# A change to a kernel

A Trainium2 kernel in Tile. Each change is traced through the code before it is run; then its result is given, and at the end why.

## The inputs

From the reference program:

~~~python
D_MODEL = 1024
BATCH = 1
SEQ = 1024
DEPTH = 1
HEAD_DIM = 64
CONV_CH = 256
CONV_WIDTH = 31
N_Q_HEADS = 12
N_KV_HEADS = 4
Q_PER_KV = N_Q_HEADS // N_KV_HEADS
NSA_WIDTH = N_Q_HEADS * HEAD_DIM
MIX_WIDTH = CONV_CH + NSA_WIDTH
KV_WIDTH = N_KV_HEADS * HEAD_DIM
CMP_LEN = 32
CMP_STRIDE = 16
CMP_HIDDEN = 256
SEL_BLOCK = 64
SEL_TOPK = 8
WINDOW = 512
Q_BLOCK = 64
N_BRANCH = 3
FORCED_BONUS = 1000.0
D_FF = -(-8 * D_MODEL // (3 * 256)) * 256
IN_COLS = 2 * CONV_CH + NSA_WIDTH + 6 * KV_WIDTH + N_BRANCH * N_Q_HEADS
EPS = 1e-6
kernel_name = "hymba_conformer_nsa_alibi_trunk"
_drawn_inputs = setup_inputs
def setup_inputs(seed: int = 0) -> dict:
    key = jax.random.key(seed)
    ks = jax.random.split(key, 20)
    f32 = jnp.float32
    def nrm(k, shape, scale):
        return jax.random.normal(k, shape, f32) * scale
    return {
        "x": nrm(ks[0], (BATCH, SEQ, D_MODEL), 1.0),
        "attn_norm": 1.0 + nrm(ks[1], (DEPTH, D_MODEL), 0.05),
        "w_in": nrm(ks[2], (DEPTH, D_MODEL, IN_COLS), D_MODEL ** -0.5),
        "conv_w": nrm(ks[3], (DEPTH, CONV_WIDTH, CONV_CH), CONV_WIDTH ** -0.5),
        "conv_b": nrm(ks[4], (DEPTH, CONV_CH), 0.01),
        "conv_ln_g": 1.0 + nrm(ks[5], (DEPTH, CONV_CH), 0.05),
        "conv_ln_b": nrm(ks[6], (DEPTH, CONV_CH), 0.01),
        "cmp_k_pe": nrm(ks[7], (DEPTH, CMP_LEN, HEAD_DIM), 0.1),
        "cmp_k_w1": nrm(ks[8], (DEPTH, CMP_LEN, HEAD_DIM, CMP_HIDDEN), (CMP_LEN * HEAD_DIM) ** -0.5),
        "cmp_k_w2": nrm(ks[9], (DEPTH, CMP_HIDDEN, HEAD_DIM), CMP_HIDDEN ** -0.5),
        "cmp_v_pe": nrm(ks[10], (DEPTH, CMP_LEN, HEAD_DIM), 0.1),
        "cmp_v_w1": nrm(ks[11], (DEPTH, CMP_LEN, HEAD_DIM, CMP_HIDDEN), (CMP_LEN * HEAD_DIM) ** -0.5),
        "cmp_v_w2": nrm(ks[12], (DEPTH, CMP_HIDDEN, HEAD_DIM), CMP_HIDDEN ** -0.5),
        "w_out": nrm(ks[13], (DEPTH, MIX_WIDTH, D_MODEL), MIX_WIDTH ** -0.5),
        "ffn_norm": 1.0 + nrm(ks[14], (DEPTH, D_MODEL), 0.05),
        "w_gate_up": nrm(ks[15], (DEPTH, D_MODEL, 2 * D_FF), D_MODEL ** -0.5),
        "w_down": nrm(ks[16], (DEPTH, D_FF, D_MODEL), D_FF ** -0.5),
        "final_norm": 1.0 + nrm(ks[17], (D_MODEL,), 0.05),
    }
def setup_inputs(seed=0):
    import zlib
    import numpy as np
    out = dict(_drawn_inputs(seed))
    spreads = {}
    factors = {'conv_b': 8.0,
     'conv_ln_g': 2.922,
     'conv_ln_b': 21.595,
     'cmp_k_pe': 38.743,
     'cmp_v_pe': 2.899}
    for name, (base, spread) in spreads.items():
        noise = np.random.default_rng([zlib.crc32(name.encode()), seed]).standard_normal(out[name].shape)
        drawn = base * np.exp(spread * noise) if base else spread * noise
        out[name] = jnp.asarray(drawn.astype(out[name].dtype))
    for name, factor in factors.items():
        out[name] = (out[name] * factor).astype(out[name].dtype)
    return out
~~~

## The kernel

This version passes the check below. Parts that the changes do not touch are left out, as marked.

~~~python
import math
from contextlib import ExitStack
import numpy as np
import concourse.bass as bass
import concourse.tile as tile
from concourse import mybir
from concourse.masks import make_identity
from concourse._compat import with_exitstack
F32 = mybir.dt.float32
F32R = mybir.dt.float32r
AF = mybir.ActivationFunctionType
ALU = mybir.AluOpType
AX = mybir.AxisListType
PSUM = bass.MemoryType.PSUM
P = 128
T = 1024
DM = 1024
NT = T // P
KT = DM // P
CONV = 256
WIDTH = 31
HEADS = 12
GROUPS = 4
REP = HEADS // GROUPS
HD = 64
DFF = 2816
NF = DFF // P
EPS = 1e-6
SCALE = HD ** -0.5
BIG = 2.0 ** 96
BIG_C = 2.0 ** 104
CLAMP = 2.0 ** 90
FORCED = 1000.0
NEG = -1.0e30
C_Q = 2 * CONV
C_KC = C_Q + HEADS * HD
C_VC = C_KC + 256
C_KS = C_VC + 256
C_VS = C_KS + 256
C_KW = C_VS + 256
C_VW = C_KW + 256
C_G = C_VW + 256
WCH = 1096
def _slopes(n):
    def pow2(m):
        start = 2.0 ** (-8.0 / m)
        return [start ** (i + 1) for i in range(m)]
    c = 2 ** math.floor(math.log2(n))
    s = pow2(n) if c == n else pow2(c) + pow2(2 * c)[0::2][: n - c]
    return [float(v) for v in np.asarray(s, dtype=np.float32)]
SLOPES = _slopes(HEADS)
RATIO_B = 0.9
RATIO_C = 1.8
LEAD_C = 6.0
@with_exitstack
def tile_hymba(ctx: ExitStack, tc, x, attn_norm, w_in, conv_w, conv_b, conv_ln_g, conv_ln_b,
               cmp_k_pe, cmp_k_w1, cmp_k_w2, cmp_v_pe, cmp_v_w1, cmp_v_w2,
               w_out, ffn_norm, w_gate_up, w_down, final_norm, out):
    nc = tc.nc
    dve, act, pool, pe, sp = nc.vector, nc.scalar, nc.gpsimd, nc.tensor, nc.sync
    def open_pool(name, side):
        stack = ExitStack()
        return stack, stack.enter_context(tc.tile_pool(name=name, bufs=1, side=side, reuse_waits="tile"))
    cp = ctx.enter_context(tc.tile_pool(name="const", bufs=1, side="left"))
    wp = ctx.enter_context(tc.tile_pool(name="weights", bufs=3, side="left"))
    ps = ctx.enter_context(tc.tile_pool(name="psum", bufs=4, space=PSUM))
    BANKS = {"s": 2, "t": 2, "o": 2, "z": 2}
    def bank(name, tag="z"):
        return ps.tile([P, 512], F32, tag=tag, name=name, bufs=BANKS[tag])
    q_d = tc.dram_tile([2, HEADS * HD, T], F32, name="q_d")
    ks_d = tc.dram_tile([2, 256, T], F32, name="ks_d")
    kw_d = tc.dram_tile([2, 256, T], F32, name="kw_d")
    vs_d = tc.dram_tile([T, GROUPS, P], F32, name="vs_d")
    vw_d = tc.dram_tile([T, GROUPS, P], F32, name="vw_d")
    mix_d = tc.dram_tile([2, DM, T], F32, name="mix_d")
# ... lines 76 to 78 left out
    ident = cp.tile([P, P], F32, name="ident")
    make_identity(nc, ident)
    mhalf = cp.tile([P, 1], F32, name="mhalf")
    dve.memset(mhalf, -0.5)
    qsc = cp.tile([P, HEADS // 2], F32, name="qsc")
    for h in range(HEADS):
        pool.memset(qsc[(h % 2) * HD:(h % 2 + 1) * HD, h // 2:h // 2 + 1], -SCALE / SLOPES[h])
    gates = cp.tile([P, NT, 36], F32, name="gates")
    kch = cp.tile([P, 256], F32R, name="kch")
    kcl = cp.tile([P, 256], F32R, name="kcl")
    vcs = cp.tile([P, GROUPS, 2, HD], F32R, name="vcs")
    base = cp.tile([P, T + 640], F32, name="base")
    MM = 0.216
    def run(gen):
        for _ in gen:
            pass
    def weave(main, fill, ratio, lead=0.0):
        due = -lead
        for d in main:
            due += d * ratio
            while due > 0:
                d2 = next(fill, None)
                if d2 is None:
                    break
                due -= d2
    class Feed:
        def __init__(self, loads):
            self.loads, self.out, self.n = loads, [], 0
        def get(self):
            self.n += 1
            while len(self.out) < min(self.n + 1, len(self.loads)):
                self.out.append(self.loads[len(self.out)]())
            return self.out[self.n - 1]
    turn = [0, "z"]
    def acc_bank(name):
        turn[0] += 1
        return bank(name, turn[1][turn[0] % len(turn[1])])
    def load_w(parts, a, b, eng=pool):
        raw = wp.tile([P, WCH], F32, tag="raw", name="w_raw", bufs=2)
        hi = wp.tile([P, WCH], F32R, tag="whi", name="w_hi")
        lo = wp.tile([P, WCH], F32R, tag="wlo", name="w_lo")
        n = a * b
        v = raw[:, :n].rearrange("p (k c) -> p k c", k=a)
        for c, src in parts:
            sp.dma_start(v[:, :, c:c + src.shape[-1]], src.rearrange("(k p) c -> p k c", p=P))
        act.copy(hi[:, :n], raw[:, :n])
        eng.tensor_sub(lo[:, :n], raw[:, :n], hi[:, :n].bitcast(F32))
        return (hi[:, :n].rearrange("p (k c) -> p k c", k=a), lo[:, :n].rearrange("p (k c) -> p k c", k=a))
    def split(hi, lo, src):
        act.copy(hi, src)
        dve.tensor_sub(lo, src, hi.bitcast(F32))
    def norm_rows(dst, src, grow, p, tmp):
        ss = p.tile([P, 1], F32, tag="ss", name="ss", bufs=4)
        act.activation(tmp, src, AF.Square, accum_out=ss)
        rs = p.tile([P, 1], F32, tag="rs", name="rs", bufs=4)
        dve.tensor_scalar(rs, ss, 1.0 / DM, EPS, op0=ALU.mult, op1=ALU.add)
        pool.tensor_tensor(rs, rs, mhalf, op=ALU.pow)
        dve.scalar_tensor_tensor(dst, src, rs, grow, op0=ALU.mult, op1=ALU.mult)
    def transpose_tile(src, hhi, hlo, col, tag="t"):
        for jj in range(2):
            b = bank("tp", tag)
            for k in range(4):
                pe.transpose(b[:, k * P:(k + 1) * P], src[:, (jj * 4 + k) * P:(jj * 4 + k + 1) * P], ident)
            b3 = b.rearrange("p (k t) -> p k t", k=4)
            split(hhi[:, jj * 4:jj * 4 + 4, col:col + P], hlo[:, jj * 4:jj * 4 + 4, col:col + P], b3)
    p1_stack, p1 = open_pool("p1", "left")
    pa_stack, pa = open_pool("pa", "right")
    def a4(name):
        return pa.tile([P, DM], F32, tag="a4", name=name, bufs=3)
    def t3(shape, dt, name, bufs=3):
        return p1.tile(shape, dt, tag=name, name=name, bufs=bufs)
    hhi = [p.tile([P, KT, 512], F32R, name=f"hhi{h}") for h, p in enumerate((pa, p1))]
    hlo = [p.tile([P, KT, 512], F32R, name=f"hlo{h}") for h, p in enumerate((pa, p1))]
    xts = []
    for t in range(NT):
        if t < 4:
            if t % 2 == 0:
                x2 = pa.tile([P, 2, DM], F32, tag="xc", name="xt", bufs=2)
            xts.append(x2[:, t % 2, :])
        elif t < 6:
            if t % 2 == 0:
                x2 = p1.tile([P, 2, DM], F32, tag="y", name="xt")
            xts.append(x2[:, t % 2, :])
        else:
            xts.append(p1.tile([P, DM], F32, tag="cacc", name="xt", bufs=2))
        sp.dma_start(xts[t], x[0, t * P:(t + 1) * P, :])
        if t == 0:
            grow = a4("grow")
            sp.dma_start(grow, attn_norm[0].partition_broadcast(P))
    for t in range(NT):
        xt = xts[t]
        xn = a4("xn")
        norm_rows(xn, xt, grow, pa, xn)
        transpose_tile(xn, hhi[t // 4], hlo[t // 4], (t % 4) * P)
    rows = a4("rows")[:, :P]
# ... lines 174 to 182 left out
    cols = p1.tile([P, P], F32, name="cols")
    dve.tensor_copy(cols, rt[:, :P])
    cb = p1.tile([P, NT, 64], F32, name="cb")
# ... lines 186 to 190 left out
    ft = p1.tile([P, NT, 16], F32, name="ft")
# ... lines 192 to 213 left out
    def win_chunk(c0):
        return load_w([(0, w_in[0, :, c0:c0 + P])], KT, P)
    def gemm_t(o, wh, wl, hf):
        n = 0
        for k in range(KT):
            for a, b in ((wh, hhi), (wl, hhi), (wh, hlo)):
                pe.matmul(o, a[:, k, :], b[hf][:, k, :], start=n == 0, stop=n == 3 * KT - 1)
                n += 1
                yield MM
    def project_d(feed, dst, row, halves, scaled=False):
        wh, wl = feed.get()
        for hf in halves:
            o = acc_bank("zo")
            yield from gemm_t(o, wh, wl, hf)
            zh = p1.tile([P, 512], F32R, tag="zh", name="zh", bufs=2)
            zl = p1.tile([P, 512], F32R, tag="zl", name="zl", bufs=2)
            if scaled:
                sc = qsc[:, row // P:row // P + 1]
                act.mul(zh, o, sc)
                dve.scalar_tensor_tensor(zl, o, sc, zh.bitcast(F32), op0=ALU.mult, op1=ALU.subtract)
            else:
                split(zh, zl, o)
            for i, z in ((0, zh), (1, zl)):
                sp.dma_start(dst[i, row:row + P, hf * 512:(hf + 1) * 512], z.bitcast(F32))
    def compress_in(c0, pe_col):
        xh = pa.tile([P, 8, GROUPS, 68], F32R, tag="xc", name="xh", bufs=2)
        xl = pa.tile([P, 8, GROUPS, 68], F32R, tag="xc", name="xl", bufs=2)
        for X in (xh, xl):
            pool.memset(X[:, :, :, 64:68].bitcast(F32), 0.0)
        for s in range(2):
            split(xh[:, :, 0, 64 + s], xl[:, :, 0, 64 + s], cols[:, pe_col + 8 * s:pe_col + 8 * s + 8])
        ws = [win_chunk(c0 + m * P) for m in range(2)]
        for hf in range(2):
            for m in range(2):
                wh, wl = ws[m]
                o = acc_bank("zc")
                run(gemm_t(o, wh, wl, hf))
                for g2 in range(2):
                    for l2 in range(2):
                        src = o[g2 * 64:(g2 + 1) * 64, :].rearrange("p (c j l) -> p j c l", j=8, l=2)[:, :, :, l2]
                        sl = slice(l2 * 64, (l2 + 1) * 64)
                        dh = xh[sl, :, m * 2 + g2, hf * 32:hf * 32 + 32]
                        dl = xl[sl, :, m * 2 + g2, hf * 32:hf * 32 + 32]
                        split(dh, dl, src)
        return xh, xl
    def compress(xh, xl, w1, w2):
        w1f = w1[0].rearrange("l d h -> (l d) h")
        hs = [bank("h0"), bank("h1")]
        n = 0
        for jc in range(4):
            wh, wl = load_w([(0, w1f[jc * 512:(jc + 1) * 512, :])], 4, 256, dve)
            for j4 in range(4):
                j, s = (jc * 4 + j4) % 8, jc // 2
                for a, b in ((wh, xh), (wl, xh), (wh, xl)):
                    for ht in range(2):
                        pe.matmul(hs[ht][:, :264], a[:, j4, ht * P:(ht + 1) * P], b[:, j, :, s:s + 66],
                                  start=n < 2, stop=n >= 94)
                        n += 1
        ah = pa.tile([P, 2, 256], F32R, tag="ah", name="ah")
        al = pa.tile([P, 2, 256], F32R, tag="al", name="al")
        for ht in range(2):
            bc = pa.tile([P, 1], F32, tag="bc", name="bc", bufs=2)
            dve.tensor_copy(bc, hs[ht][:, 64:65])
            af = pa.tile([P, 256], F32, tag="af", name="af")
            act.activation(af.rearrange("p (g n) -> p g n", g=GROUPS),
                           hs[ht][:, :264].rearrange("p (g n) -> p g n", g=GROUPS)[:, :, 0:64],
                           AF.Silu, bias=bc)
            split(ah[:, ht, :], al[:, ht, :], af)
        w2r = pa.tile([P, 2, HD], F32, tag="w2r", name="w2r")
        sp.dma_start(w2r, w2[0].rearrange("(t p) d -> p t d", p=P))
        w2h = pa.tile([P, 2, P], F32R, tag="w2h", name="w2h")
        w2l = pa.tile([P, 2, P], F32R, tag="w2l", name="w2l")
        for c in range(2):
            split(w2h[:, :, c * HD:(c + 1) * HD], w2l[:, :, c * HD:(c + 1) * HD], w2r)
        return ah, al, w2h, w2l
    def compress_k(ah, al, w2h, w2l):
        o = bank("kc", "o")
        n = 0
        for ht in range(2):
            for a, b in ((w2h, ah), (w2l, ah), (w2h, al)):
                pe.matmul(o[:, :256], a[:, ht, :], b[:, ht, :], start=n == 0, stop=n == 5)
                n += 1
        split(kch, kcl, o[:, :256])
    def compress_v(ah, al, w2h, w2l):
        o = bank("vc", "o")
        dup = pa.tile([P, 2, 2, GROUPS, 2, 64], F32R, tag="xc", name="dup", bufs=2)
        dh, dl = dup[:, 0], dup[:, 1]
        for c in range(2):
            for d, a in ((dh, ah), (dl, al)):
                dve.tensor_copy(d[:, :, :, c, :], a.bitcast(F32).rearrange("p t (g n) -> p t g n", g=GROUPS))
        for g in range(GROUPS):
            n = 0
            for ht in range(2):
                for a, b in ((dh, w2h), (dh, w2l), (dl, w2h)):
                    pe.matmul(o[:, g * HD:(g + 1) * HD], a[:, ht, g, :, :], b[:, ht, 0:HD],
                              start=n == 0, stop=n == 5)
                    n += 1
        o3 = o[:, :256].rearrange("p (g d) -> p g d", g=GROUPS)
        split(vcs[:, :, 0, :], vcs[:, :, 1, :], o3)
    def value_loads(c0, g0):
        return [lambda kh=kh: load_w([(0, w_in[0, kh * 512:(kh + 1) * 512, c0:c0 + 256]),
                                      (256, w_in[0, kh * 512:(kh + 1) * 512, C_G + g0:C_G + g0 + 18])], 4, 274)
                for kh in range(2)]
    def values(feed, g0, dst, hf):
        ws = [feed.get(), feed.get()]
        for t in range(hf * 4, hf * 4 + 4):
            o = acc_bank("vo")
            n = 0
            tt = slice((t % 4) * P, (t % 4 + 1) * P)
            for k in range(KT):
                wh, wl = ws[k // 4]
                for a, b in ((hhi, wh), (hhi, wl), (hlo, wh)):
                    pe.matmul(o[:, :274], a[hf][:, k, tt], b[:, k % 4, :], start=n == 0, stop=n == 3 * KT - 1)
                    n += 1
                    yield 0.117
            vv = p1.tile([P, GROUPS, 2, HD], F32R, tag="vv", name="vv", bufs=2)
            split(vv[:, :, 0, :], vv[:, :, 1, :], o[:, :256].rearrange("p (g d) -> p g d", g=GROUPS))
            gt = gates[:, t, g0:g0 + 18]
            act.activation(gt, o[:, 256:274], AF.Exp, scale=-1.0)
            dve.tensor_scalar(gt, gt, 1.0, None, op0=ALU.add)
            dve.reciprocal(gt, gt)
            sp.dma_start(dst[t * P:(t + 1) * P, :, :], vv.bitcast(F32).rearrange("p g s d -> p g (s d)"))
    def conv_in():
        y = p1.tile([P, 2, 30 + T], F32, tag="y", name="y")
        pool.memset(y[:, :, 0:30], 0.0)
        for ct in range(2):
            wvh, wvl = win_chunk(CONV + ct * P)
            wuh, wul = win_chunk(ct * P)
            for hf in range(2):
                ov, ou = acc_bank("cv"), acc_bank("cu")
                run(gemm_t(ov, wvh, wvl, hf))
                run(gemm_t(ou, wuh, wul, hf))
                sg = p1.tile([P, 512], F32, tag="zh", name="sg", bufs=2)
                act.activation(sg, ov, AF.Sigmoid)
                dve.tensor_mul(y[:, ct, 30 + hf * 512:30 + (hf + 1) * 512], ou, sg)
        return y
    def conv_tile(y, ct):
        ac = p1.tile([P, T], F32, tag="cacc", name="cacc", bufs=2)
        dve.tensor_scalar(ac, y[:, ct, 0:T], cols[:, ct:ct + 1], cols[:, 62 + ct:63 + ct], op0=ALU.mult, op1=ALU.add)
        for w in range(1, WIDTH):
            dve.scalar_tensor_tensor(ac, y[:, ct, w:w + T], cols[:, 2 * w + ct:2 * w + ct + 1], ac,
                                     op0=ALU.mult, op1=ALU.add)
        return ac
    def conv_norm(accs):
        for hf in range(2):
            ob = [bank("c0", "s"), bank("c1", "s")]
            for q4 in range(4):
                t = hf * 4 + q4
                b = bank("cl", "t")
                for ct in range(2):
                    pe.transpose(b[:, ct * P:(ct + 1) * P], accs[ct][:, t * P:(t + 1) * P], ident)
                st = p1.tile([P, 6], F32, tag="st", name="st", bufs=2)
                dve.bn_stats(st, b[:, :256])
                mv = p1.tile([P, 2], F32, tag="mv", name="mv", bufs=2)
                dve.bn_aggr(mv, st)
                rs = p1.tile([P, 1], F32, tag="crs", name="crs", bufs=4)
                dve.tensor_scalar(rs, mv[:, 1:2], EPS, None, op0=ALU.add)
                pool.tensor_tensor(rs, rs, mhalf, op=ALU.pow)
                cn = p1.tile([P, 256], F32, tag="cn", name="cn", bufs=2)
                dve.tensor_scalar(cn, b[:, :256], mv[:, 0:1], rs, op0=ALU.subtract, op1=ALU.mult)
                for ct in range(2):
                    pe.transpose(ob[ct][:, q4 * P:(q4 + 1) * P], cn[:, ct * P:(ct + 1) * P], ident)
            for ct in range(2):
                cf = p1.tile([P, 512], F32, tag="cf", name="cf")
                act.activation(cf, ob[ct], AF.Silu, scale=cols[:, 64 + ct:65 + ct], bias=cols[:, 66 + ct:67 + ct])
                zh = p1.tile([P, 512], F32R, tag="zh", name="mh", bufs=2)
                zl = p1.tile([P, 512], F32R, tag="zl", name="ml", bufs=2)
                split(zh, zl, cf)
                for i, z in ((0, zh), (1, zl)):
                    sp.dma_start(mix_d[i, ct * P:(ct + 1) * P, hf * 512:(hf + 1) * 512], z.bitcast(F32))
    def cmp_stage(g, qt):
        i0 = qt * 2
        qc = t3([P, REP, 256], F32R, "qc", 2)
        for w in range(2):
# ... lines 388 to 400 left out
        m = p1.tile([P, 6], F32, tag="cm", name="cm", bufs=3)
# ... lines 402 to 406 left out
        l = p1.tile([P, 6], F32, tag="cl", name="cl", bufs=3)
# ... lines 408 to 416 left out
        pct = t3([P, 3, 2, P], F32R, "pct", 2)
# ... lines 418 to 429 left out
        im = p1.tile([P, 2, 64], F32, tag="im", name="im", bufs=2)
        pool.tensor_tensor(im, s4[:, :, 0, :], s4[:, :, 1, :], op=ALU.add)
        pool.tensor_tensor(im, im, s4[:, :, 2, :], op=ALU.add)
        ib = p1.tile([P, 2, 16], F32, tag="ib", name="ib", bufs=2)
# ... lines 434 to 437 left out
        us = p1.tile([P, 2, 16], F32, tag="us", name="us", bufs=2)
        for il in range(2):
            mx = p1.tile([P, 8], F32, tag="mx", name="mx", bufs=2)
            dve.max(mx, ib[:, il, :])
            dve.match_replace(us[:, il, :], mx, ib[:, il, :], 4.0 * NEG)
        dve.tensor_tensor(us, us, ib, op=ALU.is_equal)
        ut = bank("ut", "t")
        for il in range(2):
            pe.transpose(ut[0:16, il * P:(il + 1) * P], us[:, il, :], ident)
        bt = p1.tile([16, 256], F32, tag="bt", name="bt", bufs=2)
        yield 0.22
        act.mul(bt, ut[0:16, :256], BIG)
        sp.dma_start(bias_d[g, :, (qt - 2) * 256:(qt - 1) * 256], bt)
    def attention(hf, p, bufs, extra, ratio):
        ns = 4 * (hf + 1)
        nw = T if hf else 512
        kb = 80 if hf else 64
        steps = [(g, il, br) for g in range(GROUPS) for il in range(4) for br in (1, 0)]
        kt, vt, q2s, pcts, prs, accs = {}, {}, {}, {}, {}, {}
        def size(st):
            i = hf * 4 + st[1]
            return i + 1 if st[2] == 0 else min(i + 1, 5)
        def load(st):
            g, il, br = st
            i = hf * 4 + il
            if il == 0:
                src = (ks_d, kw_d)[br]
                kk = p.tile([P, 2, ns * P], F32R, tag=f"k{br}", name="kt", bufs=bufs["k"])
                kf = kk.bitcast(F32)
                sl = src[:, g * 64:(g + 1) * 64, :ns * P]
                sp.dma_start(kf[0:64, 0, :], sl[0])
                sp.dma_start(kf[64:128, 0, :], sl[0])
                sp.dma_start(kf[0:64, 1, :], sl[1])
                if br == 1:
                    sp.dma_start(kf[64:128, 1, :], sl[1])
                elif hf:
                    sp.dma_start(kf[64:80, 1, :], hot_d)
                kt[g, br] = kk
                vv = p.tile([P, ns, P], F32R, tag=f"v{br}", name="vt", bufs=bufs["v"])
                sp.dma_start(vv.bitcast(F32), (vs_d, vw_d)[br][:ns * P, g, :].rearrange("(k p) d -> p k d", p=P))
                vt[g, br] = vv
            if br == 1:
                cols_i = slice(i * P, (i + 1) * P)
                q2 = p.tile([P, 2, REP, P], F32R, tag="q", name="q2", bufs=bufs["q"])
                qf = q2.bitcast(F32)
                qs = [q_d[w, g * 192:(g + 1) * 192, cols_i].rearrange("(r d) t -> d r t", d=HD) for w in range(2)]
                sp.dma_start(qf[0:64, 0], qs[0])
                sp.dma_start(qf[64:128, 0], qs[1])
                sp.dma_start(qf[0:64, 1], qs[0])
                if hf:
                    for r in range(REP):
                        sp.dma_start(qf[64:80, 1, r, :], bias_d[g, :, il * P:(il + 1) * P])
                q2s[g, il] = q2
                pct = p.tile([P, REP * P], F32R, tag="pct2", name="pct", bufs=bufs["q"] - 1)
                sp.dma_start(pct.bitcast(F32), pc_d[g, i // 2, :, (i % 2) * REP * P:(i % 2 + 1) * REP * P])
                pcts[g, il] = pct
        def scores(st, r):
            g, il, br = st
            if r == 0:
                load(st)
            i = hf * 4 + il
            nk = size(st)
            k0 = i + 1 - nk
            n = nk * P
            cut = {5: 384, 7: 384}.get(nk, 512)
            edges = [0, n] if n <= 512 else [0, cut, n]
            t0 = T - n if (br == 0 or nk < 5) else T
            if r == 0:
                prs[st] = [p.tile([P, REP], F32, tag="l3", name="l3", bufs=6)]
            l3 = prs[st][0]
            q2, kk_ = q2s[g, il], kt[g, br]
            pr = p.tile([P, nw], F32, tag="pr", name="pr", bufs=bufs["pr"])
            m = 3.0e38
            dur = 0.0
            for a, e in zip(edges, edges[1:]):
                s = bank("s", "s")
                sv = s[:, :e - a]
                kk = slice(k0 * P + a, k0 * P + e)
                pe.matmul(sv, q2[:, 0, r, :], kk_[:, 0, kk], start=True, stop=False)
                if br == 0:
                    pe.matmul(sv, q2[0:kb, 1, r, :], kk_[0:kb, 1, kk], start=False, stop=True)
                else:
                    pe.matmul(sv, q2[:, 0, r, :], kk_[:, 1, kk], start=False, stop=True)
                dur += 2 * max(0.107, (e - a) / 2400.0)
                mn = p.tile([P, 1], F32, tag="m", name="m", bufs=8)
                dve.tensor_tensor_reduce(pr[:, a:e], sv, base[:, t0 + a:t0 + e], SLOPES[g * REP + r], m,
                                         ALU.add, ALU.min, mn)
                m = mn
            act.activation(pr[:, :n], pr[:, :n], AF.Exp, bias=m, scale=-1.0, accum_out=l3[:, r:r + 1])
            prs[st].append(pr)
            if r == REP - 1:
                cf = p.tile([P, REP], F32, tag="cf", name="cf", bufs=6)
                dve.tensor_scalar(l3, l3, 1e-30, None, op0=ALU.max)
                gv = gates[:, i, g * 9:(g + 1) * 9].rearrange("p (r b) -> p r b", b=3)[:, :, 1 + br]
                dve.reciprocal(l3, l3)
                dve.tensor_tensor(cf, gv, l3, op=ALU.mult)
                for r2 in range(REP):
                    x_ = prs[st][1 + r2][:, :n]
                    pool.tensor_tensor(x_, x_, cf[:, r2:r2 + 1].to_broadcast([P, n]), op=ALU.mult)
            return dur
        def transposed(st, kk):
            pt = bank("pt", "t")
            for r in range(REP):
                pe.transpose(pt[:, r * P:(r + 1) * P], prs[st][1 + r][:, kk * P:(kk + 1) * P], ident)
            ph = p.tile([P, REP * P], F32R, tag="ph", name="ph", bufs=bufs["ph"])
            pl = p.tile([P, REP * P], F32R, tag="pl", name="pl", bufs=bufs["ph"])
            split(ph, pl, pt[:, :384])
            return ph, pl
        def product(st, kk, ph, pl):
            g, il, br = st
            i = hf * 4 + il
            nk = size(st)
            dur = 0.32
            if br == 1 and kk == 0:
                accs[g, il] = bank("o", "o")
                pe.matmul(accs[g, il][:, :384], vcs[:, g], pcts[g, il], start=True, stop=False)
                dur += 0.16
            o = accs[g, il]
            v = vt[g, br][:, i + 1 - nk + kk, :]
            last = br == 0 and kk == nk - 1
            pe.matmul(o[:, :384], v, ph, start=False, stop=False)
            pe.matmul(o[:, :384], v, pl, start=False, stop=last)
            if last:
                ou = p.tile([P, 384], F32, tag="ou", name="ou", bufs=2)
                act.copy(ou[64:128, :], o[64:128, :384])
                dve.tensor_tensor(ou[0:64, :], o[0:64, :384], ou[64:128, :], op=ALU.add)
                oh = p.tile([P, 384], F32R, tag="oh", name="oh")
                act.copy(oh[0:64, :], ou[0:64, :])
                pool.tensor_sub(oh[64:128, :], ou[0:64, :], oh[0:64, :].bitcast(F32))
                r0 = CONV + g * 192
                for w in range(2):
                    sp.dma_start(mix_d[w, r0:r0 + 192, i * P:(i + 1) * P].rearrange("(r d) t -> d r t", d=HD),
                                 oh[w * 64:(w + 1) * 64, :].bitcast(F32).rearrange("d (r t) -> d r t", r=REP))
            return dur
        LEAD, LAG = 7.0, 2
        room = bufs["pr"] // REP
        cost = [size(st) * 0.97 * (1 + ratio) for st in steps]
        asked = 0
        pend = []
        for n in range(-1, len(steps)):
            want, ahead = n + 2, 0.0
            while want < len(steps) and want - max(n, 0) < room and ahead < LEAD:
                ahead += cost[want - 1]
                want += 1
            want = min(want, len(steps))
            todo = [(st, r) for st in steps[asked:want] for r in range(REP)]
            asked = max(asked, want)
# ... lines 585 to 587 left out
            for k in range(m):
                if n >= 0:
# ... lines 590 to 592 left out
                    if len(pend) > LAG:
                        yield product(*pend.pop(0))
                while done * m < total * (k + 1):
                    yield scores(*todo[done])
                    done += 1
            for fn in extra.get(n, ()):
                d = fn()
                if d:
                    yield d
        for a in pend:
            yield product(*a)
    xk = compress_in(C_KC, 68)
    y = conv_in()
    accs = [conv_tile(y, 0), conv_tile(y, 1)]
    compress_k(*compress(*xk, cmp_k_w1, cmp_k_w2))
    def q_load(m):
        return lambda: win_chunk(C_Q + m * P)
    def kv_loads():
        return [lambda c=c, m=m: win_chunk(c + m * P) for m in range(2) for c in (C_KW, C_KS)]
    def kv_project(feed, hf):
        for m in range(2):
            for dst in (kw_d, ks_d):
                yield from project_d(feed, dst, m * P, (hf,))
    feed = Feed([q_load(m) for m in range(6)])
# ... lines 617 to 619 left out
    feed = Feed(value_loads(C_VS, 0) + value_loads(C_VW, 18))
    run(values(feed, 0, vs_d, 0))
    run(values(feed, 18, vw_d, 0))
    conv_norm(accs)
    for g in range(GROUPS):
        for qt in range(2):
            run(cmp_stage(g, qt))
    compress_v(*compress(*xv, cmp_v_w1, cmp_v_w2))
    run(kv_project(Feed(kv_loads()), 0))
    pa_stack.close()
    pb_stack, pb = open_pool("pb", "right")
    turn[1] = "z"
    def fill_b():
        feed = Feed([q_load(m) for m in range(6)] + value_loads(C_VS, 0) + value_loads(C_VW, 18) + kv_loads())
        for m in range(6):
            yield from project_d(feed, q_d, m * P, (1,), True)
        yield from values(feed, 0, vs_d, 1)
        yield from values(feed, 18, vw_d, 1)
        ready.append(True)
        yield from kv_project(feed, 1)
    ready = []
    fill = fill_b()
    def flush():
        while not ready:
            next(fill)
    stages = [cmp_stage(g, qt) for g in range(GROUPS) for qt in (2, 3)]
    extra = {}
    CMP0, GAP = 16, 2
    def part(s):
        def go():
            flush()
            return next(s, None)
        return go
    def rest(s):
        def go():
            next(s, None)
            return sum(s, 0.0)
        return go
    for k, s in enumerate(stages):
        at = CMP0 + k * GAP
        extra.setdefault(min(at, 31), []).append(part(s))
        extra.setdefault(min(at + 4, 31), []).append(rest(s))
    BUFS_B = dict(k=2, v=1, q=3, pr=9, ph=3)
    with tc.manual_schedule(engines={mybir.EngineType.PE}):
        for _ in range(24):
            next(fill)
        weave(attention(0, pb, BUFS_B, extra, RATIO_B), fill, RATIO_B)
        run(fill)
    p1_stack.close()
    pb_stack.close()
    pc_stack, pc = open_pool("pc", "right")
    p3_stack, p3 = open_pool("p3", "left")
    def out_loads():
        return [lambda kq=kq, ch=ch, c=c: load_w(
            [(0, w_out[0, (kq * 4 + 2 * c) * P:(kq * 4 + 2 * c + 2) * P, ch * 512:(ch + 1) * 512])], 2, 512)
            for kq in range(2) for ch in range(2) for c in range(2)]
    def ffn_loads(fp):
        return ([lambda c=c: load_w([(0, w_gate_up[0, :, c:c + P])], KT, P)
                 for f in (2 * fp, 2 * fp + 1) for c in (f * P, DFF + f * P)]
                + [lambda f=f: load_w([(0, w_down[0, f * P:(f + 1) * P, :])], 1, DM) for f in (2 * fp, 2 * fp + 1)])
    def out_proj(feed, hf, x1, tags, p):
        for t in range(4):
            sp.dma_start(x1[t], x[0, (hf * 4 + t) * P:(hf * 4 + t + 1) * P, :])
        for kq in range(2):
            mix = [p.tile([P, 4, 512], F32R, tag="act", name="mix", bufs=2) for _ in range(2)]
            for w in range(2):
                sp.dma_start(mix[w].bitcast(F32),
                             mix_d[w, kq * 512:(kq + 1) * 512, hf * 512:(hf + 1) * 512].rearrange("(k p) t -> p k t", p=P))
            for ch in range(2):
                ws = [feed.get(), feed.get()]
                for t in range(4):
                    o = bank("wo", tags[t % len(tags)])
                    n = 0
                    for k in range(4):
                        wh, wl = ws[k // 2]
                        for a, b in ((0, wh), (0, wl), (1, wh)):
                            pe.matmul(o, mix[a][:, k, t * P:(t + 1) * P], b[:, k % 2, :], start=n == 0, stop=n == 11)
                            n += 1
                            yield MM
                    xs = x1[t][:, ch * 512:(ch + 1) * 512]
                    dve.tensor_tensor(xs, o, xs, op=ALU.add)
    def load_row(vec, p):
        g = p.tile([P, DM], F32, tag="grow", name="grow")
        sp.dma_start(g, vec.partition_broadcast(P))
        return g
    def ffn_norm_in(x1, h2, tag, p):
        grow = load_row(ffn_norm[0], p)
        for t in range(4):
            xn = p.tile([P, DM], F32, tag="a4", name="xn")
            norm_rows(xn, x1[t], grow, p, xn)
            yield 4.0
            transpose_tile(xn, h2[0], h2[1], t * P, tag)
            yield 0.9
    def ffn(feed, fp, halves, tags):
        aws = {hf: pools[hf].tile([P, 2, 2, 512], F32R, tag="act", name="aw", bufs=2) for hf in halves}
        nb = 0
        for f2 in range(2):
            f = fp * 2 + f2
            wg = [feed.get(), feed.get()]
            for hf in halves:
# ... lines 720 to 731 left out
                af = p3.tile([P, 512], F32, tag="af", name="af", bufs=2)
# ... lines 733 to 737 left out
        for hf in halves:
            for t in range(4):
                for ch in range(2):
# ... lines 741 to 743 left out
                    for k in range(2):
                        wh, wl = wd[k]
                        for a, b in ((0, wh), (0, wl), (1, wh)):
# ... lines 747 to 749 left out
                            yield MM
                    xs = x1s[hf][t][:, ch * 512:(ch + 1) * 512]
                    dve.tensor_tensor(xs, o, xs, op=ALU.add)
    x1s, h2, pools = {}, {}, {}
    def half_in(feed, hf, p, tags):
        pools[hf] = p
        x1s[hf] = [p.tile([P, DM], F32, name=f"x1_{hf}_{t}") for t in range(4)]
        h2[hf] = [p.tile([P, KT, 512], F32R, name=f"h2_{hf}_{w}") for w in range(2)]
        yield from out_proj(feed, hf, x1s[hf], tags, p)
        yield from ffn_norm_in(x1s[hf], h2[hf], tags[0], p)
    def feed_forward(feed, hf, tags, fps):
        for fp in fps:
            yield from ffn(feed, fp, (hf,), tags)
    def fill_c():
        feed = Feed(out_loads() + [ld for fp in range(NF // 2) for ld in ffn_loads(fp)])
        yield from half_in(feed, 0, p3, "z")
        yield from feed_forward(feed, 0, "z", range(NF // 2))
    BUFS_C = dict(k=1, v=1, q=2, pr=9, ph=3)
    fill = fill_c()
    with tc.manual_schedule(engines={mybir.EngineType.PE}):
        weave(attention(1, pc, BUFS_C, {}, RATIO_C), fill, RATIO_C, LEAD_C)
    run(fill)
    pc_stack.close()
    pd_stack, pd = open_pool("pd", "right")
    tags = "zsotzsot"
    feed = Feed(out_loads() + [ld for fp in range(NF // 2) for ld in ffn_loads(fp)])
    run(half_in(feed, 1, pd, tags))
    run(feed_forward(feed, 1, tags, range(NF // 2)))
    grow = load_row(final_norm, p3)
    for hf in range(2):
        for t in range(4):
            xn = pools[hf].tile([P, DM], F32, tag="act", name="xo", bufs=2)
            norm_rows(xn, x1s[hf][t], grow, pd, xn)
            sp.dma_start(out[0, (hf * 4 + t) * P:(hf * 4 + t + 1) * P, :], xn)
    pd_stack.close()
    p3_stack.close()
_INS = ['x', 'attn_norm', 'w_in', 'conv_w', 'conv_b', 'conv_ln_g', 'conv_ln_b',
        'cmp_k_pe', 'cmp_k_w1', 'cmp_k_w2', 'cmp_v_pe', 'cmp_v_w1', 'cmp_v_w2',
        'w_out', 'ffn_norm', 'w_gate_up', 'w_down', 'final_norm']
_OUTS = [((1, 1024, 1024), 'float32')]
def kernel(**inputs):
# ... lines 791 to 797 left out
    for name in _INS:
        a = _np.ascontiguousarray(inputs[name])
        arrays[f"in_{name}_dram"] = a
        args.append(nc.dram_tensor(f"in_{name}_dram", a.shape, _mybir.dt.from_np(a.dtype), kind="ExternalInput").ap())
    for i, (shape, dtype) in enumerate(_OUTS):
        dt = _mybir.dt.from_np(_np.dtype(dtype))
        args.append(nc.dram_tensor(f"out_{i}_dram", shape, dt, kind="ExternalOutput").ap())
# ... lines 805 to 810 left out
~~~

## The check

Each version is built for the chip and then run in the instruction-level simulator with its race detector on. The run must end, and the outputs must be finite and agree with the reference within bounds. A version can fail by a data race, a semaphore race, a deadlock, NaN or inf, wrong values, a read of memory that it has not written, or a refusal by the build. The simulator fills memory that was never written with NaN and refuses most reads of bytes that still belong to an earlier tile. Tile gives a tile its slot at its first write; tiles of one tag take their slots in the order in which the code first writes them, while other ready work may be reordered; a deadlock over slots is found when the kernel is built. The race detector takes semaphore waits and drains, with what follows from them, as order. Queue order serves between TensorE's matmuls and transposes, except in the row-tile case below; on another engine it does not order a compute instruction's write after an earlier compute instruction's read, whatever the distance. It also counts as data races, when nothing orders them, two engines on one PSUM bank and 32-partition quadrant, reads included; two matmuls from different row tiles of one tiling mode into one bank and quadrant; and two Pool instructions in which different Q7 cores both read or both write the same 16 partitions, the cores being counted from each operand's start partition. A wait on an engine's compute instruction covers its earlier compute instructions. Most reads of SBUF or PSUM bytes last written under another tensor's name are refused, padding included.

## Change 1, to the kernel above

~~~diff
--- before.py
+++ after.py
@@ -49,9 +49,14 @@
     s = pow2(n) if c == n else pow2(c) + pow2(2 * c)[0::2][: n - c]
     return [float(v) for v in np.asarray(s, dtype=np.float32)]
 SLOPES = _slopes(HEADS)
-RATIO_B = 0.9
-RATIO_C = 1.8
-LEAD_C = 6.0
+RATIO_B = 0.8
+RATIO_C = 1.6
+RATIO_D = 0.7
+LEAD_C = 8.0
+LEAD_D = 0.0
+FIRST_B = 24
+CMP_AT = (9, 11, 14, 16, 20, 22, 25, 27)
+CMP_LAT = 3
 @with_exitstack
 def tile_hymba(ctx: ExitStack, tc, x, attn_norm, w_in, conv_w, conv_b, conv_ln_g, conv_ln_b,
                cmp_k_pe, cmp_k_w1, cmp_k_w2, cmp_v_pe, cmp_v_w1, cmp_v_w2,
@@ -95,6 +100,8 @@
     def weave(main, fill, ratio, lead=0.0):
         due = -lead
         for d in main:
+            if d < 0:
+                return
             due += d * ratio
             while due > 0:
                 d2 = next(fill, None)
@@ -142,6 +149,7 @@
             b3 = b.rearrange("p (k t) -> p k t", k=4)
             split(hhi[:, jj * 4:jj * 4 + 4, col:col + P], hlo[:, jj * 4:jj * 4 + 4, col:col + P], b3)
     p1_stack, p1 = open_pool("p1", "left")
+    p2_stack, p2 = open_pool("p2", "left")
     pa_stack, pa = open_pool("pa", "right")
     def a4(name):
         return pa.tile([P, DM], F32, tag="a4", name=name, bufs=3)
@@ -157,10 +165,10 @@
             xts.append(x2[:, t % 2, :])
         elif t < 6:
             if t % 2 == 0:
-                x2 = p1.tile([P, 2, DM], F32, tag="y", name="xt")
+                x2 = p2.tile([P, 2, DM], F32, tag="y", name="xt")
             xts.append(x2[:, t % 2, :])
         else:
-            xts.append(p1.tile([P, DM], F32, tag="cacc", name="xt", bufs=2))
+            xts.append(p2.tile([P, DM], F32, tag="cacc", name="xt", bufs=2))
         sp.dma_start(xts[t], x[0, t * P:(t + 1) * P, :])
         if t == 0:
             grow = a4("grow")
@@ -334,7 +342,7 @@
             dve.reciprocal(gt, gt)
             sp.dma_start(dst[t * P:(t + 1) * P, :, :], vv.bitcast(F32).rearrange("p g s d -> p g (s d)"))
     def conv_in():
-        y = p1.tile([P, 2, 30 + T], F32, tag="y", name="y")
+        y = p2.tile([P, 2, 30 + T], F32, tag="y", name="y")
         pool.memset(y[:, :, 0:30], 0.0)
         for ct in range(2):
             wvh, wvl = win_chunk(CONV + ct * P)
@@ -348,7 +356,7 @@
                 dve.tensor_mul(y[:, ct, 30 + hf * 512:30 + (hf + 1) * 512], ou, sg)
         return y
     def conv_tile(y, ct):
-        ac = p1.tile([P, T], F32, tag="cacc", name="cacc", bufs=2)
+        ac = p2.tile([P, T], F32, tag="cacc", name="cacc", bufs=2)
         dve.tensor_scalar(ac, y[:, ct, 0:T], cols[:, ct:ct + 1], cols[:, 62 + ct:63 + ct], op0=ALU.mult, op1=ALU.add)
         for w in range(1, WIDTH):
             dve.scalar_tensor_tensor(ac, y[:, ct, w:w + T], cols[:, 2 * w + ct:2 * w + ct + 1], ac,
@@ -362,19 +370,19 @@
                 b = bank("cl", "t")
                 for ct in range(2):
                     pe.transpose(b[:, ct * P:(ct + 1) * P], accs[ct][:, t * P:(t + 1) * P], ident)
-                st = p1.tile([P, 6], F32, tag="st", name="st", bufs=2)
+                st = p2.tile([P, 6], F32, tag="st", name="st", bufs=2)
                 dve.bn_stats(st, b[:, :256])
-                mv = p1.tile([P, 2], F32, tag="mv", name="mv", bufs=2)
+                mv = p2.tile([P, 2], F32, tag="mv", name="mv", bufs=2)
                 dve.bn_aggr(mv, st)
-                rs = p1.tile([P, 1], F32, tag="crs", name="crs", bufs=4)
+                rs = p2.tile([P, 1], F32, tag="crs", name="crs", bufs=4)
                 dve.tensor_scalar(rs, mv[:, 1:2], EPS, None, op0=ALU.add)
                 pool.tensor_tensor(rs, rs, mhalf, op=ALU.pow)
-                cn = p1.tile([P, 256], F32, tag="cn", name="cn", bufs=2)
+                cn = p2.tile([P, 256], F32, tag="cn", name="cn", bufs=2)
                 dve.tensor_scalar(cn, b[:, :256], mv[:, 0:1], rs, op0=ALU.subtract, op1=ALU.mult)
                 for ct in range(2):
                     pe.transpose(ob[ct][:, q4 * P:(q4 + 1) * P], cn[:, ct * P:(ct + 1) * P], ident)
             for ct in range(2):
-                cf = p1.tile([P, 512], F32, tag="cf", name="cf")
+                cf = p2.tile([P, 512], F32, tag="cf", name="cf")
                 act.activation(cf, ob[ct], AF.Silu, scale=cols[:, 64 + ct:65 + ct], bias=cols[:, 66 + ct:67 + ct])
                 zh = p1.tile([P, 512], F32R, tag="zh", name="mh", bufs=2)
                 zl = p1.tile([P, 512], F32R, tag="zl", name="ml", bufs=2)
@@ -448,21 +456,19 @@
         yield 0.22
         act.mul(bt, ut[0:16, :256], BIG)
         sp.dma_start(bias_d[g, :, (qt - 2) * 256:(qt - 1) * 256], bt)
-    def attention(hf, p, bufs, extra, ratio):
-        ns = 4 * (hf + 1)
-        nw = T if hf else 512
-        kb = 80 if hf else 64
-        steps = [(g, il, br) for g in range(GROUPS) for il in range(4) for br in (1, 0)]
+    def attention(p, bufs, extra, ratio):
+        steps = [(hf, g, il, br) for hf in range(2) for g in range(GROUPS) for il in range(4) for br in (1, 0)]
         kt, vt, q2s, pcts, prs, accs = {}, {}, {}, {}, {}, {}
         def size(st):
-            i = hf * 4 + st[1]
-            return i + 1 if st[2] == 0 else min(i + 1, 5)
+            i = st[0] * 4 + st[2]
+            return i + 1 if st[3] == 0 else min(i + 1, 5)
         def load(st):
-            g, il, br = st
+            hf, g, il, br = st
             i = hf * 4 + il
+            ns = 4 * (hf + 1)
             if il == 0:
                 src = (ks_d, kw_d)[br]
-                kk = p.tile([P, 2, ns * P], F32R, tag=f"k{br}", name="kt", bufs=bufs["k"])
+                kk = p.tile([P, 2, T], F32R, tag=f"k{br}", name="kt", bufs=bufs["k"])[:, :, :ns * P]
                 kf = kk.bitcast(F32)
                 sl = src[:, g * 64:(g + 1) * 64, :ns * P]
                 sp.dma_start(kf[0:64, 0, :], sl[0])
@@ -472,10 +478,10 @@
                     sp.dma_start(kf[64:128, 1, :], sl[1])
                 elif hf:
                     sp.dma_start(kf[64:80, 1, :], hot_d)
-                kt[g, br] = kk
-                vv = p.tile([P, ns, P], F32R, tag=f"v{br}", name="vt", bufs=bufs["v"])
+                kt[hf, g, br] = kk
+                vv = p.tile([P, NT, P], F32R, tag=f"v{br}", name="vt", bufs=bufs["v"])[:, :ns, :]
                 sp.dma_start(vv.bitcast(F32), (vs_d, vw_d)[br][:ns * P, g, :].rearrange("(k p) d -> p k d", p=P))
-                vt[g, br] = vv
+                vt[hf, g, br] = vv
             if br == 1:
                 cols_i = slice(i * P, (i + 1) * P)
                 q2 = p.tile([P, 2, REP, P], F32R, tag="q", name="q2", bufs=bufs["q"])
@@ -487,12 +493,13 @@
                 if hf:
                     for r in range(REP):
                         sp.dma_start(qf[64:80, 1, r, :], bias_d[g, :, il * P:(il + 1) * P])
-                q2s[g, il] = q2
+                q2s[hf, g, il] = q2
                 pct = p.tile([P, REP * P], F32R, tag="pct2", name="pct", bufs=bufs["q"] - 1)
                 sp.dma_start(pct.bitcast(F32), pc_d[g, i // 2, :, (i % 2) * REP * P:(i % 2 + 1) * REP * P])
-                pcts[g, il] = pct
+                pcts[hf, g, il] = pct
         def scores(st, r):
-            g, il, br = st
+            hf, g, il, br = st
+            kb = 80 if hf else 64
             if r == 0:
                 load(st)
             i = hf * 4 + il
@@ -505,8 +512,8 @@
             if r == 0:
                 prs[st] = [p.tile([P, REP], F32, tag="l3", name="l3", bufs=6)]
             l3 = prs[st][0]
-            q2, kk_ = q2s[g, il], kt[g, br]
-            pr = p.tile([P, nw], F32, tag="pr", name="pr", bufs=bufs["pr"])
+            q2, kk_ = q2s[hf, g, il], kt[hf, g, br]
+            pr = p.tile([P, T], F32, tag="pr", name="pr", bufs=bufs["pr"])
             m = 3.0e38
             dur = 0.0
             for a, e in zip(edges, edges[1:]):
@@ -544,16 +551,16 @@
             split(ph, pl, pt[:, :384])
             return ph, pl
         def product(st, kk, ph, pl):
-            g, il, br = st
+            hf, g, il, br = st
             i = hf * 4 + il
             nk = size(st)
             dur = 0.32
             if br == 1 and kk == 0:
-                accs[g, il] = bank("o", "o")
-                pe.matmul(accs[g, il][:, :384], vcs[:, g], pcts[g, il], start=True, stop=False)
+                accs[hf, g, il] = bank("o", "o")
+                pe.matmul(accs[hf, g, il][:, :384], vcs[:, g], pcts[hf, g, il], start=True, stop=False)
                 dur += 0.16
-            o = accs[g, il]
-            v = vt[g, br][:, i + 1 - nk + kk, :]
+            o = accs[hf, g, il]
+            v = vt[hf, g, br][:, i + 1 - nk + kk, :]
             last = br == 0 and kk == nk - 1
             pe.matmul(o[:, :384], v, ph, start=False, stop=False)
             pe.matmul(o[:, :384], v, pl, start=False, stop=last)
@@ -571,7 +578,7 @@
             return dur
         LEAD, LAG = 7.0, 2
         room = bufs["pr"] // REP
-        cost = [size(st) * 0.97 * (1 + ratio) for st in steps]
+        cost = [size(st) * 0.97 * (1 + ratio[st[0]]) for st in steps]
         asked = 0
         pend = []
         for n in range(-1, len(steps)):
@@ -599,6 +606,8 @@
                 d = fn()
                 if d:
                     yield d
+            if n == len(steps) // 2 - 1:
+                yield -1.0
         for a in pend:
             yield product(*a)
     xk = compress_in(C_KC, 68)
@@ -626,28 +635,36 @@
             run(cmp_stage(g, qt))
     compress_v(*compress(*xv, cmp_v_w1, cmp_v_w2))
     run(kv_project(Feed(kv_loads()), 0))
+    p2_stack.close()
     pa_stack.close()
-    pb_stack, pb = open_pool("pb", "right")
+    pc_stack, pc = open_pool("pc", "right")
     turn[1] = "z"
+    done = set()
     def fill_b():
-        feed = Feed([q_load(m) for m in range(6)] + value_loads(C_VS, 0) + value_loads(C_VW, 18) + kv_loads())
-        for m in range(6):
-            yield from project_d(feed, q_d, m * P, (1,), True)
-        yield from values(feed, 0, vs_d, 1)
-        yield from values(feed, 18, vw_d, 1)
-        ready.append(True)
-        yield from kv_project(feed, 1)
-    ready = []
+        f1 = Feed([q_load(0), q_load(1)] + value_loads(C_VS, 0) + [q_load(2)] + kv_loads()[:2] + value_loads(C_VW, 18)
+                  + [q_load(m) for m in (3, 4, 5)] + kv_loads()[2:])
+        for m in (0, 1):
+            yield from project_d(f1, q_d, m * P, (1,), True)
+        yield from values(f1, 0, vs_d, 1)
+        done.add(0)
+        yield from project_d(f1, q_d, 2 * P, (1,), True)
+        done.add(1)
+        for dst in (kw_d, ks_d):
+            yield from project_d(f1, dst, 0, (1,))
+        yield from values(f1, 18, vw_d, 1)
+        for m in (3, 4):
+            yield from project_d(f1, q_d, m * P, (1,), True)
+        done.add(2)
+        yield from project_d(f1, q_d, 5 * P, (1,), True)
+        done.add(3)
+        for dst in (kw_d, ks_d):
+            yield from project_d(f1, dst, P, (1,))
+        done.add(4)
     fill = fill_b()
-    def flush():
-        while not ready:
-            next(fill)
-    stages = [cmp_stage(g, qt) for g in range(GROUPS) for qt in (2, 3)]
-    extra = {}
-    CMP0, GAP = 16, 2
-    def part(s):
+    def part(g, s):
         def go():
-            flush()
+            while g not in done:
+                next(fill)
             return next(s, None)
         return go
     def rest(s):
@@ -655,19 +672,20 @@
             next(s, None)
             return sum(s, 0.0)
         return go
-    for k, s in enumerate(stages):
-        at = CMP0 + k * GAP
-        extra.setdefault(min(at, 31), []).append(part(s))
-        extra.setdefault(min(at + 4, 31), []).append(rest(s))
-    BUFS_B = dict(k=2, v=1, q=3, pr=9, ph=3)
+    extra = {}
+    for k, at in enumerate(CMP_AT):
+        g, qt = k // 2, 2 + k % 2
+        s = cmp_stage(g, qt)
+        extra.setdefault(min(at, 31), []).append(part(g, s))
+        extra.setdefault(min(at + CMP_LAT, 31), []).append(rest(s))
+    BUFS = dict(k=1, v=1, q=2, pr=9, ph=3)
+    main = attention(pc, BUFS, extra, (RATIO_B, RATIO_C))
     with tc.manual_schedule(engines={mybir.EngineType.PE}):
-        for _ in range(24):
+        for _ in range(FIRST_B):
             next(fill)
-        weave(attention(0, pb, BUFS_B, extra, RATIO_B), fill, RATIO_B)
+        weave(main, fill, RATIO_B)
         run(fill)
     p1_stack.close()
-    pb_stack.close()
-    pc_stack, pc = open_pool("pc", "right")
     p3_stack, p3 = open_pool("p3", "left")
     def out_loads():
         return [lambda kq=kq, ch=ch, c=c: load_w(
@@ -764,16 +782,15 @@
         feed = Feed(out_loads() + [ld for fp in range(NF // 2) for ld in ffn_loads(fp)])
         yield from half_in(feed, 0, p3, "z")
         yield from feed_forward(feed, 0, "z", range(NF // 2))
-    BUFS_C = dict(k=1, v=1, q=2, pr=9, ph=3)
     fill = fill_c()
+    tags = "zsotzsot"
     with tc.manual_schedule(engines={mybir.EngineType.PE}):
-        weave(attention(1, pc, BUFS_C, {}, RATIO_C), fill, RATIO_C, LEAD_C)
-    run(fill)
-    pc_stack.close()
-    pd_stack, pd = open_pool("pd", "right")
-    tags = "zsotzsot"
-    feed = Feed(out_loads() + [ld for fp in range(NF // 2) for ld in ffn_loads(fp)])
-    run(half_in(feed, 1, pd, tags))
+        weave(main, fill, RATIO_C, LEAD_C)
+        pc_stack.close()
+        pd_stack, pd = open_pool("pd", "right")
+        feed = Feed(out_loads() + [ld for fp in range(NF // 2) for ld in ffn_loads(fp)])
+        weave(half_in(feed, 1, pd, "so"), fill, RATIO_D, LEAD_D)
+        run(fill)
     run(feed_forward(feed, 1, tags, range(NF // 2)))
     grow = load_row(final_norm, p3)
     for hf in range(2):
~~~

### Trace

1. The diff by hunk.
- Constants: new ratios and leads, `FIRST_B`, `CMP_AT`, `CMP_LAT`.
- `weave`: returns on a negative duration.
- New left pool `p2`: takes tags `y`, `cacc`, `st`, `mv`, `crs`, `cn`, `cf` out of `p1`.
- `attention`: 64 steps over both halves, keys gain `hf`; `kt`, `vt`, `pr` are full size and sliced; sentinel `yield -1.0`.
- Phase B: `p2` and `pa` close, `pc` opens in place of `pb`; `fill_b` reordered, with `done` marks and new `extra` positions.
- `main` crosses from phase B into phase C; `p1` closes between.
- Phase D: `pc` closes and `pd` opens inside the manual schedule; `half_in(feed, 1, pd, "so")` is woven with the old `fill`. Weight pool `wp` unchanged.

2. Sentinel. `len(steps)` is 64, so `n == 31` yields -1.0. `weave` returns from a `for` over a generator that the name `main` still holds, so it is not closed. The second `weave(main, fill, RATIO_C, LEAD_C)` resumes at n = 32 with `pend` intact. The local `done` of `attention` is assigned by `done += 1`, so it does not touch the outer set. Closed.

3. Feed order in `fill_b`. Loads: q0, q1, vs×2, q2, kw0, ks0, vw×2, q3, q4, q5, kw1, ks1. Consumers: projects 0 and 1, `values` (two gets), project 2, `kw_d`/`ks_d` at row 0, `values`, 3, 4, 5, `kw_d`/`ks_d` at row P. They match.

4. Does a stage read q or gates before they are written? Group 0 needs rows 0 to 191 (m 0, 1) and gate columns 0 to 8; `done.add(0)` follows both. Group 1 needs m 1, 2: `done.add(1)`. Group 2 needs m 3, 4 and the gates from `values(f1, 18, ...)`: `done.add(2)`. Group 3 needs m 4, 5: `done.add(3)`. Part of `cmp_stage` is left out; the printed names need no more.

5. Does half 1 start before its data? `room` is 3, so at n = 30 or 31 the steps asked reach about 33, all group 0. Their k, v and q were forced out by step 20 at the latest, through `while g not in done` for group 2. Bias for group 0 is finished by n = 14 (positions 9+3 and 11+3). Groups 2 and 3 need `kw_d`/`ks_d` rows from P on, finished by `run(fill)` after the first weave, long before step 48. The last `rest` is at 27+3 = 30. Closed.

6. Stage overlap: starts 9, 11, 14, 16, 20, 22, 25, 27, ends three later. At 14 and 25 the `rest` is inserted before the next `part`. At most two stages are open, as before.

7. Sliced tiles. For hf = 0 `kt` is written and read only below 512 columns. With br = 0 and hf = 0, rows 64 and up of plane 1 are unwritten, but `kb` is 64. With hf = 1, `hot_d` and `bias_d` fill 64:80. Every byte read was written under its own tile. Closed.

8. Space in phase B. Against `pb`: k stays 16384; v +4096; q -3072; `pct2` -1536; `pr` +18432; net +17920 bytes. `p2` frees 8432 + 8192 + 2048 + 2048 = 20720 and more. It fits. `pc` in phase C has the old `BUFS_C` sizes.

9. Pool order: `p2` sits above `p1` on the left and closes first. `p1` closes at the sentinel; `attention` uses only `pc`, `gates`, `base`, `vcs`, `ident` and DRAM. `pc` closes once `main` is exhausted. Closed.

10. Is `fill_c` finished when phase D starts? Main half 1: block counts per group are 26 + 20 = 46, 184 in all, each about 0.97 as in `cost`, so about 178. Times 1.6, less 8, gives near 277 units of fill. `fill_c` holds 192·0.216 ≈ 41 for `out_proj`, about 20 for the norm, and 11 passes of `ffn`. One pass has, for two f, 2·24 gate/up matmuls each (≈ 21), a yield of 3.0, plus 4·2·2·3 = 48 down matmuls (≈ 10), so about 375 in total. Some 160 units remain: `fill` stops inside an `ffn` pass. Lines of `ffn` are left out, but `wg = [feed.get(), feed.get()]` and the `wd[k]` reads are printed.

11. Which weight slots do the two generators hold? `load_w` writes `tag="whi"` and `tag="wlo"` from `wp` with `bufs=3`. `Feed.get` keeps one load beyond the one handed out. An `ffn` at the start of its gate/up part holds A and B, with C prefetched: three slots, all full, all with reads to come.

12. First trips of phase D. `half_in` enters `out_proj`; `ws = [feed.get(), feed.get()]` on the second Feed loads D, E, then F. D must take a slot of A, B or C, so its `act.copy(hi...)` waits until every matmul on that tile is done. `weave` then takes the first `out_proj` matmul, which reads D, before it calls `next(fill)` for the remaining matmuls on A and B. This is inside `with tc.manual_schedule(engines={mybir.EngineType.PE})`, the block that holds TensorE to the written order; the Trainium skill also says that MATMULs start and complete in program order. So the matmul on D stands ahead of the matmuls on A that would release D's slot: D's copy waits on A's readers, these stand behind D's matmul, and that waits on D's copy.

13. Could the stopping point of `fill` avoid this? If it stopped just where A and B have had their last read, D and E could load. But `out_proj` keeps two weights for 4·12 = 48 matmuls, while each of those calls adds 0.216·0.7 ≈ 0.15 of fill, so `fill` runs about 7 units in that time and takes its own pairs for f or for `wd`. Two live pairs make four tiles on three slots, before either prefetch. Over the four `ws` pairs (192 matmuls, about 29 units of fill, close to a whole pass) the clash returns whatever the phase. Before the change, `run(fill)` drained the old Feed before the new one was made, and `attention` uses no `wp` tile.

14. Remaining: PSUM tags in phase D are `so` for `half_in` against `z` for fill, so no bank is shared. `x1s`, `h2` and `pools` are keyed by half. The later `feed_forward(feed, 1, ...)` runs alone. No fault there.

15. Weighing: phases A to C close. Phase D interleaves two Feeds over three `whi`/`wlo` slots with TensorE in written order, which needs at least four live weights. It is a slot cycle, met when the kernel is built, before any value is computed. What could spare it is only TensorE being free to reorder there, against the manual schedule. Forecast: a deadlock.

Verdict before the run: it deadlocks (chance of passing: 8 in 100).

### Result

The version deadlocked.

~~~text
DeadlockException: Deadlock detected!
Tile w_hi_10980 (needed by I-10983, InstTensorCopy from kernel.py::131) is waiting for a slot of tag 'whi' of pool 'weights' (bufs=3); all of that tag's slots are held by w_hi_10768, w_hi_10927, w_hi_10933.
Tile w_raw_10991 (needed by I-10994, InstDMACopy from kernel.py::130) is waiting for a slot of tag 'raw' of pool 'weights' (bufs=2); all of that tag's slots are held by w_raw_10979, w_raw_10985.
Tile mix_11198 (needed by I-11200, InstDMACopy from kernel.py::704) is waiting for a slot of tag 'act' of pool 'pd' (bufs=2); all of that tag's slots are held by mix_10975, mix_10976.
If the tiles on a line above must be live at the same time, raise bufs= for their tag or give some of them another tag.
  line 822, in kernel: with _tile.TileContext(nc, schedule_with_timeline_sim=True) as tc:
~~~

## Trying a fix

Step 12 found it: `w_hi_10980` is the second Feed's first weight, while `w_hi_10768`, `w_hi_10927` and `w_hi_10933` are `fill`'s pair and prefetch. The raw and mix lines follow from that wait. The `out_proj` weights need separate room; the not yet written `h2` slots offer it.

~~~diff
--- before.py
+++ after.py
@@ -121,8 +121,11 @@
         turn[0] += 1
         return bank(name, turn[1][turn[0] % len(turn[1])])
-    def load_w(parts, a, b, eng=pool):
+    def load_w(parts, a, b, eng=pool, dst=None):
         raw = wp.tile([P, WCH], F32, tag="raw", name="w_raw", bufs=2)
-        hi = wp.tile([P, WCH], F32R, tag="whi", name="w_hi")
-        lo = wp.tile([P, WCH], F32R, tag="wlo", name="w_lo")
+        if dst is None:
+            hi = wp.tile([P, WCH], F32R, tag="whi", name="w_hi")
+            lo = wp.tile([P, WCH], F32R, tag="wlo", name="w_lo")
+        else:
+            hi, lo = dst
         n = a * b
         v = raw[:, :n].rearrange("p (k c) -> p k c", k=a)
@@ -688,7 +691,8 @@
     p1_stack.close()
     p3_stack, p3 = open_pool("p3", "left")
-    def out_loads():
+    def out_loads(ring=None):
         return [lambda kq=kq, ch=ch, c=c: load_w(
-            [(0, w_out[0, (kq * 4 + 2 * c) * P:(kq * 4 + 2 * c + 2) * P, ch * 512:(ch + 1) * 512])], 2, 512)
+            [(0, w_out[0, (kq * 4 + 2 * c) * P:(kq * 4 + 2 * c + 2) * P, ch * 512:(ch + 1) * 512])], 2, 512, pool,
+            None if ring is None else [w[:, ch * 2 + c, :] for w in ring])
             for kq in range(2) for ch in range(2) for c in range(2)]
     def ffn_loads(fp):
@@ -773,5 +777,5 @@
         pools[hf] = p
         x1s[hf] = [p.tile([P, DM], F32, name=f"x1_{hf}_{t}") for t in range(4)]
-        h2[hf] = [p.tile([P, KT, 512], F32R, name=f"h2_{hf}_{w}") for w in range(2)]
+        h2[hf] = [p.tile([P, KT, 512], F32R, tag="h2", name=f"h2_{hf}_{w}", bufs=2) for w in range(2)]
         yield from out_proj(feed, hf, x1s[hf], tags, p)
         yield from ffn_norm_in(x1s[hf], h2[hf], tags[0], p)
@@ -789,7 +793,9 @@
         pc_stack.close()
         pd_stack, pd = open_pool("pd", "right")
-        feed = Feed(out_loads() + [ld for fp in range(NF // 2) for ld in ffn_loads(fp)])
+        ring = [pd.tile([P, 4, 1024], F32R, tag="h2", name=f"wring{w}", bufs=2) for w in range(2)]
+        feed = Feed(out_loads(ring))
         weave(half_in(feed, 1, pd, "so"), fill, RATIO_D, LEAD_D)
         run(fill)
+    feed = Feed([ld for fp in range(NF // 2) for ld in ffn_loads(fp)])
     run(feed_forward(feed, 1, tags, range(NF // 2)))
     grow = load_row(final_norm, p3)
~~~

During the weave only `fill` takes `whi` and `wlo`. The eight `out_proj` loads cycle through four places of 4096 bytes in two tiles of 16384, exactly the `h2` size, so space stays the same. Three places are live at once, and each rewrite follows readers already traced. `h2` is first written after the last read of the ring. The shared `raw` slots wait only on earlier work. A later fault hidden by the build error remains possible. Chance of passing: 83 in 100.

The patched version passed the check.

The run confirms that the slot cycle is gone and that no second fault lay behind it for the check; it was not run on a chip. The patch cures the fault: `half_in` is still woven with `fill`. It gives up the early load of the first `ffn` weights, whose new `feed` starts after `run(fill)`. That the three holders are `fill`'s pair and prefetch rests partly on left-out lines of `ffn`. Draining with `run(fill)` before `half_in` would also remove the cycle, but that was not run, and it loses the weave.

## Why change 1 failed

The rule comes from the message's first line and its remedy: tiles that must be live at the same time need slots of their own. Where `tc.manual_schedule` fixes TensorE's order, a tile that TensorE reads may wait only for a slot whose TensorE readers are all written before its own first one. The earlier kernel kept to this: `run(fill)` emptied the first `Feed` before the second was used.

On a chip. The build stops while the instructions are being ordered, so no program exists and nothing reaches a chip.

The trace in hindsight. The trace's forecast was right. Steps 11 and 12 decided it.

Step 9 is false in "uses only `pc`, `gates`, `base`, `vcs`, `ident` and DRAM": `attention` also takes PSUM tiles of `ps` through `bank`; its closing on `p1` stands.

Recounted: 17920 and 20720 bytes, 184 blocks, 277 units of fill, about 34 per `ffn` pass.

Steps 10, 11 and 13 rest partly on left-out lines of `ffn`. The result settles that `fill` was unfinished, not whether it stood in the gate/up or the down part.

To carry over. When a change interleaves two generators that load through one tag under a fixed TensorE order, add the weights each holds, prefetch included, and compare with `bufs`. Then check whether a TensorE reader of a new tile is written before the last TensorE reader of a tile whose slot it needs.
